# A change to a kernel

A Trainium2 kernel in raw Bass. Each change is traced through the code before it is run; then its result is given, and at the end why.

## The inputs

From the reference program:

~~~python
D_MODEL = 1024
BATCH = 1
SEQ = 512
DEPTH = 1
DEC_BATCH = 8
DEC_SEQ = 1
PAST_LEN = 2048
PAGE_SIZE = 128
D_MIX = 2 * D_MODEL
D_ATTN = D_MIX // 2
D_SSM = D_MIX - D_ATTN
MLA_HEADS = 8
QK_NOPE = 128
QK_ROPE = 64
V_HEAD = D_ATTN // MLA_HEADS
Q_RANK = 384
KV_RANK = 256
ROPE_THETA = 10000.0
SOFTMAX_SCALE = (QK_NOPE + QK_ROPE) ** -0.5
SSD_HEADDIM = 64
SSD_HEADS = D_SSM // SSD_HEADDIM
SSD_GROUPS = 2
HEADS_PER_GROUP = SSD_HEADS // SSD_GROUPS
D_STATE = 128
CONV_W = 4
CONV_DIM = D_SSM + 2 * SSD_GROUPS * D_STATE
CHUNK = 128
Q_BLOCK = 128
EPS = 1e-6
NEG_BIG = -1e30
SPLIT_POINTS = (Q_RANK,
                Q_RANK + KV_RANK,
                Q_RANK + KV_RANK + QK_ROPE,
                Q_RANK + KV_RANK + QK_ROPE + D_ATTN,
                Q_RANK + KV_RANK + QK_ROPE + D_ATTN + D_SSM,
                Q_RANK + KV_RANK + QK_ROPE + D_ATTN + D_SSM + CONV_DIM)
D_IN_PROJ = SPLIT_POINTS[-1] + SSD_HEADS
kernel_name = 'hymba_mla_ssd_decode_step'
~~~

The reference program's inputs, by name, type and shape:

~~~text
x_prompt: float32 [1, 512, 1024]
x_sample: float32 [8, 1, 1024]
cache_ckv: float32 [1, 160, 128, 256]
cache_krope: float32 [1, 160, 128, 64]
state_conv: float32 [1, 8, 3, 1536]
state_ssm: float32 [1, 8, 16, 64, 128]
page_table: int32 [8, 16]
norm_pre: float32 [1, 1024]
w_in: float32 [1, 1024, 4304]
q_a_norm: float32 [1, 384]
w_q_b: float32 [1, 384, 1536]
kv_a_norm: float32 [1, 256]
w_uk: float32 [1, 256, 8, 128]
w_uv: float32 [1, 256, 8, 128]
conv_w: float32 [1, 4, 1536]
conv_b: float32 [1, 1536]
dt_bias: float32 [1, 16]
a_log: float32 [1, 16]
d_skip: float32 [1, 16]
ssm_norm: float32 [1, 1024]
w_out: float32 [1, 2048, 1024]
norm_post: float32 [1, 1024]
~~~

## The kernel

This version passes the check below. Parts that the changes do not touch are left out, as marked.

~~~python
import concourse.bass as bass
from concourse import mybir
from contextlib import ExitStack
F = mybir.dt.float32
R = mybir.dt.float32r
I32 = mybir.dt.int32
ALU = mybir.AluOpType
ACT = mybir.ActivationFunctionType
AX = mybir.AxisListType
P = 128
D = 1024
NT, NB = 512, 8
TT = NT + NB
HALF = TT // 2
KD = D // P
H, NOPE, ROPE, VH = 8, 128, 64, 128
QR, KVR = 384, 256
SH, HD, GR, NS = 16, 64, 2, 128
CH, NCH = 128, 4
XT = 12
# ... lines 21 to 30 left out
NIN = 40
UNIT0, _u = [], 0
for _it in ITEMS:
    UNIT0.append(_u)
    _u += {"in": 2, "qb": 4, "out": 0 if _it[-1] == 0 else 2}[_it[0]]
# ... lines 36 to 43 stand in the diff
T_E0, T_E1, T_RQ, T_RK = range(4)
NORM_TILES = [8, 3, 2, 4, 4, 8]
# ... lines 46 to 55 left out
XI = {}
for _i, _it in enumerate(ITEMS[:NIN]):
    if _it[0] == "in" and TILES[_it[1]][0] in "zx":
        (ZT if TILES[_it[1]][0] == "z" else XI)[TILES[_it[1]][1]] = _i
TB = TT * 4
A_, B_, C_, D_, K_ = 0, 16 * TB, 32 * TB, 44 * TB, 56 * TB
F_ = K_ + 4 * TB
G_ = F_ + 24576
H_ = G_ + 36864
def build(nc, a):
    ctx = ExitStack()
    BASE = (nc.sbuf_base + 63) // 64 * 64
    def at(name, shape, dt, off):
        return nc.alloc_sbuf_tensor_at(name, shape, dt, offset=BASE + off).ap()
    def sem(name):
        return ctx.enter_context(nc.semaphore(name))
# ... lines 72 to 75 left out
    w_uk = at("w_uk", [P, H, 2, NOPE], F, A_ + 4 * TB)
    w_uv = [at("w_uv0", [P, 2, 512], F, C_ + 8 * TB), at("w_uv1", [P, 2, 512], F, A_ + 29184)]
    mix_lo = at("mix_lo", [P, 16, TT], R, A_)
    z = at("z", [P, 16, TT], F, B_)
    mix_hi = at("mix_hi", [P, 16, TT], R, B_)
# ... lines 81 to 92 left out
    w_ukT = at("w_ukT", [P, H, KVR], F, B_ + 12 * TB)
    xbc = at("xbc", [P, XT, TT], F, C_)
# ... lines 95 to 98 left out
    xraw = at("xraw", [P, KD, TT], F, D_)
# ... lines 100 to 106 left out
    bcs = at("bcs", [P, 4, NB, NS], F, F_)
    hring = at("hring", [P, 2, 8, NS], F, F_ + 16384)
# ... lines 109 to 111 left out
    btok = at("btok", [P, NCH, GR, NS], F, G_ + 16384)
# ... lines 113 to 115 left out
    v = at("v", [P, NCH, H * VH], F, G_)
# ... lines 117 to 119 left out
    r_pre = at("r_pre", [P, TT], F, H_)
# ... lines 121 to 123 left out
    sqs = at("sqs", [P, TT], F, H_ + 5 * TB)
# ... lines 125 to 129 left out
    for name, shape in (("cm", [P, 5, P]), ("cols", [P, NCOL]), ("rows", [P, 2, SH]), ("qlp", [P, 2, NB, 32]),
                        ("qrl", [P, NB, 32]), ("qru", [P, NB, 32]), ("ckbc", [P, 2, KVR]), ("olT", [P, 2, 2, P]),
                        ("xlast", [P, XT, 11]), ("dtt", [P, 80]), ("nacum", [P, 64]), ("toend", [P, 64]),
                        ("ealast", [P, 64]), ("nmh", [P, 2, NPAGE + 1]), ("alpha", [P, NSTEP]), ("rs", [P, NSTEP]), ("lsum", [P, 2]), ("epsc", [P, 1]), ("nmx", [P, 8]),
# ... lines 134 to 137 left out
        small[name] = at(name, shape, F, o)
        if name == "qlp":
# ... lines 140 to 145 stand in the diff
            gq = at("gq", [P, 8, NB], F, o + 512)
            gsum = at("gsum", [P, GR, NB], F, o + 768)
# ... lines 148 to 154 left out
    def col(c):
        return cols[:, c:c + 1]
# ... lines 157 to 160 left out
    bc_dram = nc.dram_tensor("bc_dram", [4 * NB, NS], F, kind="Internal").ap()
    s_const = sem("const_loaded")
    s_x = [sem(f"x_loaded{k}") for k in range(4)]
    s_wl = [sem(f"w_loaded{s}") for s in range(2)]
    s_uk = sem("w_ukT_loaded")
    s_pt = sem("page_table_loaded")
    s_pl = [sem(f"page_loaded{s}") for s in range(4)]
    s_out = sem("stored")
    s_acd, s_dsd, s_bcd = sem("acum_in_dram"), sem("dts_in_dram"), sem("bc_in_dram")
    s_ea, s_dx, s_bcs, s_sts = sem("ea_loaded"), sem("dx_loaded"), sem("bcs_loaded"), sem("conv_state_loaded")
    s_ssm, s_xr, s_cv = sem("final_state_stored"), sem("x_reloaded"), sem("conv_tail_stored")
    s_acb = [sem(f"acb_loaded{s}") for s in range(6)]
    s_hl = [sem(f"state_loaded{s}") for s in range(2)]
    s_hst = [sem(f"state_stored{s}") for s in range(2)]
    s_kv = [sem(f"w_uv_loaded{s}") for s in range(2)]
    a_xhi, a_whi, a_sq, a_rt = sem("xw_hi_done"), sem("w_hi_done"), sem("squares_done"), sem("roots_done")
    a_qhi, a_dt, a_silu, a_tap = sem("qn_hi_done"), sem("dt_exp_done"), sem("silu_done"), sem("conv_tap_done")
    a_prob, a_ptb, a_zs = sem("sample_prob_done"), sem("ptb_copied"), sem("z_silu_done")
    a_cvs, a_bct, a_cp, a_dx = sem("conv_sample_silu"), sem("bc_t_copied"), sem("b_cb_copied"), sem("dx_exp_done")
    a_ea, a_dec, a_h, a_mhi = sem("ea_done"), sem("decay_done"), sem("state_decayed"), sem("mix_hi_done")
    a_v, a_k, a_p, a_pt = sem("v_copied"), sem("k_copied"), sem("probs_done"), sem("probs_t_copied")
    v_xlo, v_wlo, v_r, v_ev = sem("xw_lo_done"), sem("w_lo_done"), sem("norm_factor_done"), sem("projection_out")
    v_order, v_aux, v_qa, v_qlo, v_ck = sem("vector_order"), sem("aux_read"), sem("qa_scaled"), sem("qn_lo_done"), sem("ckv_done")
    v_rq, v_dt, v_conv, v_smx, v_ol = (sem("q_rope_done"), sem("dt_steps"), sem("conv_done"), sem("sample_max_done"),
# ... lines 185 to 191 stand in the diff
    p_acc, p_half, p_ss, p_aux = sem("acc_full"), sem("out_first_half_used"), sem("square_totals"), sem("aux_full")
    p_sc, p_tr, p_pv, p_pn = sem("page_scored"), sem("prob_transposed"), sem("o_lat_transposed"), sem("page_values_done")
    v_upd = sem("o_lat_updated")
    v_scaled, g_scaled, g_fin = sem("out_scaled"), sem("last_out_scaled"), sem("last_out_done")
    p_sq, p_tot, g_xe, v_gs, v_sn = sem("square_summed"), sem("group_total"), sem("x_to_end_done"), sem("sample_gated"), sem("sample_normed")
    p_x, p_b, p_cb, p_st, p_y = sem("xs_transposed"), sem("b_transposed"), sem("cb_full"), sem("state_full"), sem("y_full")
    p_bct, p_v, p_os, p_k = sem("bc_transposed"), sem("v_full"), sem("o_sample_full"), sem("k_full")
    p_s, p_pt, p_o = sem("s_full"), sem("pt_full"), sem("o_full")
    s_cols, s_rot, s_rows = sem("cols_loaded"), sem("rotations_loaded"), sem("rows_loaded")
    halves = [slice(0, HALF), slice(HALF, TT)]
    def steps(i, r=None):
        return [n for n, (item, k) in enumerate(SLOT) if item == i and r in (None, k // 8)]
    def sums(i, r):
        return [n for n, (item, k) in enumerate(VSLOT) if item == i and k // 8 == r]
    def quarters_of(h):
        todo = [(b, t) for b in (SAMPLE_SSD[h] if h < H else []) for t in range(8)]
        n = len(todo) // 4
        return [todo[n * k:n * k + n] for k in range(4)]
    def poff(qb):
        return P * qb * (qb + 1) // 2
    def toff(kb):
        return 512 * kb - P * kb * (kb - 1) // 2
    block = ctx.enter_context(nc.Block())
    @block.sync
    def _(sp):
        def load_item(i):
            it, s = ITEMS[i], i % 2
            if i >= 2:
# ... lines 220 to 235 left out
        for k in range(4):
            sp.dma_start(xraw[:, 2 * k:2 * k + 2, :], a["xT"][:, 2 * k:2 * k + 2, :]).then_inc(s_x[k], 16)
# ... lines 238 to 247 left out
        for i in range(NIN):
            if i + 2 < NIN:
# ... lines 250 to 261 stand in the diff
        sp.dma_start(a["o_tail"], a["conv_tail"]).then_inc(s_cv, 16)
# ... lines 263 to 271 left out
        def load_dxs():
            for k in range(2):
                for hh in range(2):
                    sp.dma_start(dxs[64 * hh:64 * hh + 64, k, :, :],
                                 ds_dram[k].rearrange("(t u) b -> u t b", u=2)[hh].partition_broadcast(64)).then_inc(s_dx, 16)
        def load_state(b):
            if b >= 2:
                sp.wait_ge(s_hst[b % 2], 16 * (b // 2))
# ... lines 280 to 286 stand in the diff
                sp.wait_ge(p_y, (h - 6) // 2 + 1)
# ... lines 288 to 310 left out
        sp.dma_start(bcs, bc_dram.rearrange("(k b) n -> k b n", k=4).partition_broadcast(P)).then_inc(s_bcs, 16)
# ... lines 312 to 315 left out
        for b in range(NB):
# ... lines 317 to 325 stand in the diff
        sp.dma_start(xres, a["xT"]).then_inc(s_xr, 16)
        for i in range(NIN + 2, len(ITEMS)):
# ... lines 328 to 333 left out
            sp.dma_start(a["o_y"][:, m, :], outp[:, m, :]).then_inc(s_out, 16)
        sp.wait_ge(s_ssm, 16)
        sp.wait_ge(s_cv, 16)
        sp.wait_ge(s_out, 16 * 11)
    @block.scalar
    def _(act):
        def hi(i):
            s, n = i % 2, 768 if ITEMS[i][0] == "qb" else 1024
            act.wait_ge(s_wl[s], 16 * (i // 2 + 1))
            if i >= 2 and ITEMS[i - 2][0] == "out" and ITEMS[i - 2][2] == 0:
                act.wait_ge(p_half, ITEMS[i - 2][1] + 1)
            elif i >= 2:
                act.wait_ge(p_acc, UNIT0[i - 1])
            act.activation(w_hi[s][:, 0:n], w_raw[s][:, 0:n], ACT.Copy).then_inc(a_whi, 1)
        def square(inst, j, src):
            n, width = SQ0[inst] + j, NT if inst in (3, 4) else TT
            if inst in (3, 4):
                act.wait_ge(p_st, 2 * NCH)
                if n - SQ0[3] >= 2:
                    act.wait_ge(p_sq, n - SQ0[3] - 1)
            else:
                if inst == 5:
                    act.wait_ge(p_sq, 8)
                need = SUM0[inst] + (max(j - 2, 1) if j >= 2 else 0)
                if need:
                    act.wait_ge(g_sq, need)
            dst = sq[n % 2][:, 0:width]
            if inst == 5:
                dst = dst.rearrange("p (h n) -> p h n", h=2)
            act.activation(dst, src, ACT.Square).then_inc(a_sq, 1)
        def root(inst, dst):
            for h in range(2):
                act.wait_ge(p_ss, (2 * inst if inst < 5 else 6) + h + 1)
                act.activation(dst[:, halves[h]], px[:, h, 0:HALF], ACT.Sqrt, bias=epsc, scale=1.0 / NORM_WIDTH[inst])\
                   .then_inc(a_rt, 1)
        def group_root(g, dst):
            act.wait_ge(p_tot, g + 1)
            act.activation(dst[:, 0:NT], px[:, g, :], ACT.Sqrt, bias=epsc, scale=1.0 / NORM_WIDTH[3 + g]).then_inc(a_rt, 1)
        def tap(t):
            act.wait_ge(v_ev, UNIT0[XI[t]] + 2)
            if t >= 2:
                act.wait_ge(a_silu, t - 1)
            act.activation(u[t % 2][:, 0:NT], xbc[:, t, 0:NT], ACT.Copy, scale=col(C_CW + 4 * t + 3)).then_inc(a_tap, 1)
        def silu_x(t):
            act.wait_ge(v_conv, t + 1)
            act.wait_ge(g_last, t + 1)
            act.activation(xbc[:, t, 0:NT], u[t % 2][:, 0:NT], ACT.Silu, bias=col(C_CB + t)).then_inc(a_silu, 1)
# ... lines 381 to 383 left out
        def copy_ptb(n):
# ... lines 385 to 387 left out
            act.activation(ptb[:, n % 2, :], px[:, 2, 0:P], ACT.Copy).then_inc(a_ptb, 1)
# ... lines 389 to 398 left out
        act.wait_ge(g_init, 7)
# ... lines 400 to 408 stand in the diff
                if n:
                    copy_ptb(n - 1)
                sample_exp(n)
            if i + 2 < NIN:
                hi(i + 2)
            if i == 0:
                root(0, r_pre)
            if i == 3:
                for k in range(3):
                    act.wait_ge(v_ev, 2 * k + 2)
                    square(1, k, first[:, k, :])
            if i == 5:
                root(1, r_q)
                for k in range(2):
                    act.wait_ge(v_ev, 2 * (3 + k) + 2)
                    square(2, k, first[:, 3 + k, :])
            if i == 6:
                root(2, r_kv)
# ... lines 427 to 438 stand in the diff
            if i == 17:
                for t in range(4):
                    silu_z(t)
            for t in range(1, XT + 2, 2):
                if i == XI[1] + t:
# ... lines 444 to 449 stand in the diff
            if i in (ZT[7] + 1, ZT[11] + 1):
                for t in range(4, 8) if i == ZT[7] + 1 else range(8, 12):
                    silu_z(t)
        copy_ptb(NSTEP - 1)
        for k in range(2):
            act.wait_ge(p_b, k + 1)
            act.activation(btok[:, 2 * k:2 * k + 2], px[:, k, :].rearrange("p (c g n) -> p c g n", c=2, g=2), ACT.Copy)\
               .then_inc(a_cp, 1)
        for g in range(2):
            act.wait_ge(p_cb, g + 1)
            act.activation(cbt[:, g, :], px[:, 2 + g, :], ACT.Copy).then_inc(a_cp, 1)
# ... lines 461 to 463 left out
        act.activation(xbc[:, 0:8, NT:TT], cvs[:, 0, 0:8], ACT.Silu).then_inc(a_cvs, 1)
# ... lines 465 to 470 left out
        def state_decay(b, t):
            if t == 0:
                act.wait_ge(s_hl[b % 2], 16 * (b // 2 + 1))
            act.activation(hring[:, b % 2, t, :], hring[:, b % 2, t, :], ACT.Copy, scale=dxs[:, 1, t, b:b + 1]).then_inc(a_h, 1)
# ... lines 475 to 478 left out
        act.activation(u[1][0:32, 0:P], px[0:32, 2, 0:P], ACT.Copy).then_inc(a_bct, 1)
# ... lines 480 to 482 left out
        act.activation(dxs[:, 1], dxs[:, 1], ACT.Exp).then_inc(a_dx, 1)
        def gated_square(t):
            act.wait_ge(g_gate, t + 1)
# ... lines 486 to 497 stand in the diff
        def copy_k(h):
# ... lines 499 to 501 left out
            act.activation(kn[:, h % 2, :], pm[:, 0, :], ACT.Copy).then_inc(a_k, 1)
        def exps(h, b):
            act.wait_ge(v_m, 4 * h + b + 1)
            if h >= 2:
                act.wait_ge(p_pt, 4 * (h - 1))
            i0, n, k = poff(b), P * (b + 1), 4 * (h % 2) + b
            act.activation(pr[:, h % 2, i0:i0 + n], px[:, b, 0:n], ACT.Exp, bias=nmx[:, k:k + 1], accum_out=rsum[:, k:k + 1])\
               .then_inc(a_p, 1)
        def copy_pt(h, b):
            n_ = 4 * h + b
            act.wait_ge(p_pt, n_ + 1)
            if n_ >= 4:
                act.wait_ge(p_o, n_ - 3)
            act.activation(pt[:, toff(b):toff(b) + 512 - P * b], pm[:, 1 + b % 2, 0:512 - P * b], ACT.Copy).then_inc(a_pt, 1)
        def mix_high(h):
# ... lines 517 to 548 stand in the diff
        act.wait_ge(v_sn, 1)
        act.activation(mix_hi[:, 8:16, NT:TT], gs, ACT.Copy).then_inc(a_mhi, 1)
        for i in range(NIN, len(ITEMS)):
            if i + 2 < len(ITEMS):
                hi(i + 2)
            if ITEMS[i][2] == 1:
                act.wait_ge(p_acc, UNIT0[i + 1])
                square(5, ITEMS[i][1], pm[:, UNIT0[i] % 4:UNIT0[i] % 4 + 2, 0:HALF])
        root(5, r_pre)
    @block.vector
    def _(dve):
        order = [0]
        def link(ins):
            order[0] += 1
            ins.then_inc(v_order, 1)
            dve.wait_ge(v_order, order[0])
        def lo(i):
            s, n = i % 2, 768 if ITEMS[i][0] == "qb" else 1024
            dve.wait_ge(a_whi, i + 1)
            dve.tensor_tensor(w_lo[s][:, 0:n], w_raw[s][:, 0:n], w_hi[s][:, 0:n].bitcast(F), ALU.subtract)\
               .then_inc(v_wlo, 1)
        def evac(i):
            it = ITEMS[i]
            for r in range(UNIT0[i + 1] - UNIT0[i]):
                due = [(SLOT[n], sample_max, n) for n in steps(i, r)] + [(VSLOT[n], sample_sum, n) for n in sums(i, r)]
# ... lines 574 to 578 left out
                if i == 0:
                    inverse(0, r_pre, (h,))
                dve.wait_ge(p_acc, n + 1)
                src = pm[:, n % 4, 0:HALF]
                if it[0] == "in":
                    kind, k = TILES[it[1]]
                    dst = {"qa": lambda: first[:, k, :], "c": lambda: first[:, 3 + k, :], "kd": lambda: first[:, 5, :],
                           "z": lambda: z[:, k, :], "x": lambda: xbc[:, k, :]}[kind]()
                    dve.tensor_tensor(dst[:, halves[h]], src, r_pre[:, halves[h]], ALU.mult).then_inc(v_ev, 1)
                else:
                    dve.tensor_scalar(q[:, 2 * it[1] + r // 2, halves[h]], src, SCALE, None, ALU.mult).then_inc(v_ev, 1)
        def inverse(inst, r, parts=(0, 1)):
            for h in (0,) if inst in (3, 4) else parts:
                x = r[:, 0:NT] if inst in (3, 4) else r[:, halves[h]]
                dve.wait_ge(a_rt, TOT0[inst] + h + 1)
                dve.reciprocal(x, x).then_inc(v_r, 1)
                dve.wait_ge(v_r, INV0[inst] + h + 1)
        def rope_k():
# ... lines 597 to 605 left out
            link(dve.tensor_tensor(krz[0][0:64, :], sq[0][0:64, :], sq[1][0:64, :], ALU.add))
            link(dve.tensor_tensor(krz[1][64:128, :], sq[0][64:128, :], sq[1][64:128, :], ALU.add))
        def rope_q(r):
# ... lines 609 to 616 left out
            dve.tensor_tensor(q[:, 8 + r, :], q[:, 8 + r, :], sq[0], ALU.add).then_inc(v_rq, 1)
            dve.wait_ge(v_rq, r + 1)
        def conv(t):
            dve.wait_ge(a_tap, t + 1)
            b = u[t % 2]
            for s in range(1, 4):
                last = dve.scalar_tensor_tensor(b[:, s:NT], xbc[:, t, 0:NT - s], col(C_CW + 4 * t + 3 - s), b[:, s:NT],
                                                ALU.mult, ALU.add)
# ... lines 625 to 634 left out
        def sample_sum(n):
# ... lines 636 to 640 left out
            link(dve.scalar_tensor_tensor(own, own, alpha[:, n:n + 1], rs[:, n:n + 1], ALU.mult, ALU.add))
            dve.wait_ge(p_pn, n + 1)
            dve.scalar_tensor_tensor(ckbc[:, g, :], ckbc[:, g, :], alpha[:, n:n + 1], px[:, 3, 0:KVR], ALU.mult, ALU.add)\
# ... lines 644 to 652 left out
        for k in range(KD):
            dve.wait_ge(a_xhi, k + 1)
            dve.scalar_tensor_tensor(xw_lo[:, k, :], xraw[:, k, :], col(C_PRE + k), xw_hi[:, k, :].bitcast(F),
                                     ALU.mult, ALU.subtract).then_inc(v_xlo, 1)
            if k == 0:
                lo(0)
        lo(1)
        for i in range(NIN):
            evac(i)
            if i + 2 < NIN:
                lo(i + 2)
            if i == 6:
                inverse(1, r_q)
                for k in range(3):
                    dve.tensor_tensor(first[:, k, :], first[:, k, :], r_q, ALU.mult).then_inc(v_qa, 1)
            if i == 7:
                for k in range(3):
                    dve.wait_ge(a_qhi, k + 1)
                    dve.wait_ge(v_qa, k + 1)
                    dve.scalar_tensor_tensor(qn_lo[:, k, :], first[:, k, :], col(C_QA + k), qn_hi[:, k, :].bitcast(F),
                                             ALU.mult, ALU.subtract).then_inc(v_qlo, 1)
                inverse(2, r_kv)
                for k in range(2):
                    dve.scalar_tensor_tensor(ckv[:, k, :], first[:, 3 + k, :], col(C_KV + k), r_kv,
                                             ALU.mult, ALU.mult).then_inc(v_ck, 1)
# ... lines 678 to 684 stand in the diff
                bias4 = rows[:, 0:1, :].to_broadcast([P, NCH, SH])
                link(dve.tensor_tensor(dtw[:, 0, 0:64].rearrange("p (c h) -> p c h", c=NCH),
                                       px[:, 0, 0:64].rearrange("p (c h) -> p c h", c=NCH), bias4, ALU.add))
                dve.tensor_tensor(dtw[0:NB, 0, 64:80], px[0:NB, 0, 64:80], rows[0:NB, 0, :], ALU.add).then_inc(v_aux, 1)
# ... lines 689 to 695 stand in the diff
                link(dve.reciprocal(w, w))
# ... lines 697 to 699 left out
                for c in (15, 13, 11, 9, 7, 5, 3):
                    link(dve.scalar_tensor_tensor(w, w, 1.0 / c, s2, ALU.add, ALU.mult))
                link(dve.scalar_tensor_tensor(w, w, 1.0, s1, ALU.add, ALU.mult))
                link(dve.scalar_tensor_tensor(dtt, w, 2.0, m, ALU.mult, ALU.add))
                da = dtw[:, 5, :].rearrange("p (c h) -> p c h", c=5)
# ... lines 705 to 711 stand in the diff
                link(dve.tensor_tensor(dtw[:, 1, 0:64], px[:, 1, 64:128], dtw[:, 0, 0:64], ALU.subtract))
                dve.tensor_copy(dtw[:, 2, 0:64], px[:, 1, 64:128]).then_inc(v_aux, 1)
# ... lines 714 to 727 stand in the diff
                rope_q(2 * (i - 15))
                rope_q(2 * (i - 15) + 1)
            if i == 17:
                dve.wait_ge(p_aux, X_QL)
                dve.wait_ge(g_init, 7)
                for r in range(2):
                    link(dve.tensor_copy(qlp[:, r, :, 0:H].rearrange("p b h -> p h b"),
                                         px[:, 0, 64 * r:64 * r + 64].rearrange("p (h b) -> p h b", h=H)))
                dup = px[:, 1, 0:64].rearrange("p (h b) -> p h b", h=H)
                link(dve.tensor_copy(qrl[0:64, :, 0:H].rearrange("p b h -> p h b"), dup[0:64]))
                dve.tensor_copy(qru[64:128, :, 0:H].rearrange("p b h -> p h b"), dup[64:128]).then_inc(v_aux, 1)
# ... lines 739 to 742 left out
            for t in range(XT):
                if i == XI[t | 1] + 2:
                    conv(t)
        sample_sum(NSTEP - 1)
# ... lines 747 to 749 left out
        def sample_conv():
            dve.wait_ge(s_sts, 16)
            link(dve.tensor_tensor(cvs[:, 0], xbc[:, :, NT:TT], taps[:, :, 3:4].to_broadcast(new), ALU.mult))
            for k in range(3):
                link(dve.tensor_tensor(cvs[:, 1], stS[:, :, k, :], taps[:, :, k:k + 1].to_broadcast(new), ALU.mult))
                link(dve.tensor_tensor(cvs[:, 0], cvs[:, 0], cvs[:, 1], ALU.add))
            dve.tensor_tensor(cvs[:, 0], cvs[:, 0], cols[:, C_CB:C_CB + XT].unsqueeze(2).to_broadcast(new), ALU.add)\
# ... lines 757 to 766 left out
        def state(n):
# ... lines 768 to 772 left out
            if c:
                dve.tensor_tensor(st[:, c, cs], u[0][:, 0:512], px[:, n % 2, :], ALU.add).then_inc(v_st, 1)
# ... lines 775 to 788 left out
        def y_pair(t):
            dve.wait_ge(p_y, t + 1)
            dve.wait_ge(a_ea, 1)
            k = 2 * t % 4
# ... lines 793 to 807 stand in the diff
                                     scale=1.0, scalar=0.0, op0=ALU.mult, op1=ALU.add,
                                     accum_out=ys[:, t, b:b + 1]).then_inc(v_dot, 1)
        head(0)
        head(1)
        for t in range(8):
            if t < 7:
                head(2 * t + 2)
                head(2 * t + 3)
# ... lines 816 to 842 stand in the diff
            def inverse_sum(b):
# ... lines 844 to 846 left out
            if h < H:
                for b in range(4):
# ... lines 849 to 860 stand in the diff
                link(dve.tensor_copy(b[:, NT:TT], z[:, k, NT:TT]))
# ... lines 862 to 880 stand in the diff
        link(dve.tensor_tensor(gs, gs, cols[:, C_SN:C_SN + 8].unsqueeze(2).to_broadcast([P, 8, NB]), ALU.mult))
        dve.tensor_tensor(gs.rearrange("p (g t) b -> p g t b", g=GR), gs.rearrange("p (g t) b -> p g t b", g=GR),
# ... lines 883 to 889 stand in the diff
                lo(i + 2)
            if ITEMS[i][2] == 1:
                for h in range(2):
                    n = UNIT0[i] + h
                    dve.wait_ge(a_sq, SQ0[5] + ITEMS[i][1] + 1)
                    dve.tensor_scalar(outp[:, ITEMS[i][1], halves[h]], pm[:, n % 4, 0:HALF], col(C_PN + ITEMS[i][1]), None,
                                      ALU.mult).then_inc(v_ev, 1)
        inverse(5, r_pre)
        dve.wait_ge(s_xr, 16)
        for m in range(SHARE + 1):
            if m < SHARE:
                dve.tensor_tensor(outp[:, m, :], outp[:, m, :], r_pre, ALU.mult).then_inc(v_scaled, 1)
            if m:
                dve.wait_ge(v_scaled, m)
                dve.tensor_tensor(outp[:, m - 1, :], outp[:, m - 1, :], xres[:, m - 1, :], ALU.add).then_inc(v_fin, 1)
    @block.gpsimd
    def _(pool):
# ... lines 907 to 917 left out
        def total(inst):
            for j in range(SUMS[inst]):
                pool.wait_ge(a_sq, SQ0[inst] + j + 2)
                if j == 0 and inst:
                    pool.wait_ge(p_ss, 2 * inst if inst < 5 else 6)
                if SUM0[inst] + j:
                    pool.wait_ge(g_sq, SUM0[inst] + j)
                first_in = sq[SQ0[inst] % 2] if j == 0 else sqs
                pool.tensor_tensor(sqs, first_in, sq[(SQ0[inst] + j + 1) % 2], ALU.add).then_inc(g_sq, 1)
        for inst in range(3):
            total(inst)
        for t in range(XT):
            pool.wait_ge(v_ev, UNIT0[XI[t]] + 2)
            pool.tensor_copy(xlast[:, t, :], xbc[:, t, NT - 3:TT]).then_inc(g_last, 1)
        def masked(h):
            pool.wait_ge(s_acb[h % 6], 16 * (h // 6 + 1))
            x = dec[:, h % 6, :].rearrange("p (c l) -> p c l", c=NCH)
            pool.tensor_tensor(x, x, cm[:, M_ML:M_ML + 1, :].to_broadcast([P, NCH, CH]), ALU.add).then_inc(g_acm, 1)
# ... lines 936 to 947 left out
        for t in range(8):
# ... lines 949 to 952 left out
            pool.wait_ge(a_zs, 16)
# ... lines 954 to 959 stand in the diff
                pool.tensor_scalar(x, x, rsum[:, k:k + 1], 0.0, ALU.mult, ALU.add).then_inc(g_n, 1)
        total(5)
        pool.wait_ge(s_xr, 16)
        for m in range(SHARE, 8):
            for h in range(2):
                pool.wait_ge(v_r, INV0[5] + h + 1)
                x = outp[:, m, halves[h]]
                pool.tensor_tensor(x, x, r_pre[:, halves[h]], ALU.mult).then_inc(g_scaled, 1)
                pool.wait_ge(g_scaled, 2 * (m - SHARE) + h + 1)
                pool.tensor_tensor(x, x, xres[:, m, halves[h]], ALU.add).then_inc(g_fin, 1)
    @block.tensor
    def _(pe):
        def three(out, wl, wh, xl, xh, start, stop):
            pe.matmul(out, wl, xh, start=start, stop=False)
            pe.matmul(out, wh, xl, start=False, stop=False)
            return pe.matmul(out, wh, xh, start=False, stop=stop)
        def project(i):
            it, s = ITEMS[i], i % 2
            place = {SLOT[n][1]: n for n in steps(i)}
# ... lines 979 to 981 left out
            for r in range(UNIT0[i + 1] - UNIT0[i]):
# ... lines 983 to 987 left out
                for k in range(nk):
# ... lines 989 to 1002 left out
                    if (i, 8 * r + k) in VSLOT:
                        values(VSLOT.index((i, 8 * r + k)))
                        if VSLOT.index((i, 8 * r + k)) == NPAGE:
                            o_lat_t(0)
        def norm_total(inst):
            pe.wait_ge(s_const, 16)
            pe.wait_ge(g_sq, SUM0[inst + 1])
            if inst:
                pe.wait_ge(a_rt, TOT0[inst])
            for h in range(2):
                if inst == 5:
                    pe.wait_ge(a_sq, SQ0[6])
                    pe.matmul(px[:, h, 0:HALF], cm[:, M_ONE, :], sq[(SQ0[6] - 1) % 2][:, halves[h]], start=True, stop=False)
                pe.matmul(px[:, h, 0:HALF], cm[:, M_ONE, :], sqs[:, halves[h]], start=inst != 5, stop=True).then_inc(p_ss, 1)
# ... lines 1017 to 1051 left out
        def extras(i):
# ... lines 1053 to 1056 left out
            if i == 7:
                pe.wait_ge(s_rot, 64)
                pe.wait_ge(a_rt, 6)
                for h in range(2):
# ... lines 1061 to 1083 stand in the diff
                last.then_inc(p_aux, 1)
            if i in (15, 16):
# ... lines 1086 to 1092 left out
            if i == 17:
                pe.wait_ge(v_rq, 4)
                pe.wait_ge(s_uk, 16)
                for r in range(2):
                    for h in range(H):
                        pe.matmul(px[:, 0, 64 * r + NB * h:64 * r + NB * h + NB], w_ukT[:, h, P * r:P * r + P],
                                  q[:, h, NT:TT], start=True, stop=True)
                for h in range(H):
# ... lines 1101 to 1111 left out
        for i in range(NIN):
            project(i)
            extras(i)
        prob_t(NSTEP - 1)
        values(NSTEP - 1)
        o_lat_t(1)
        pe.wait_ge(v_ol, 3)
        pe.wait_ge(a_ptb, NSTEP)
        pe.wait_ge(a_silu, XT)
        for k in range(2):
            for c in range(2 * k, 2 * k + 2):
                for g in range(2):
                    last = pe.transpose(px[:, k, 256 * (c % 2) + P * g:256 * (c % 2) + P * g + P],
                                        xbc[:, 8 + g, CH * c:CH * c + CH], cm[:, M_ID, :])
            last.then_inc(p_b, 1)
        pe.wait_ge(v_ol, 4)
        for g in range(2):
            for c in range(NCH):
                cs = slice(CH * c, CH * c + CH)
                last = pe.matmul(px[:, 2 + g, cs], xbc[:, 8 + g, cs], xbc[:, 10 + g, cs], start=True, stop=True)
            last.then_inc(p_cb, 1)
        def xs_t(n):
# ... lines 1134 to 1137 left out
            for k in range(4):
                last = pe.transpose(pm[:, n % 4, P * k:P * k + P], xbc[:, 4 * g + k, CH * c:CH * c + CH], cm[:, M_ID, :])
# ... lines 1140 to 1156 left out
        def square_sum(t):
            pe.wait_ge(a_sq, SQ0[3] + t + 1)
            last = pe.matmul(px[:, t // 4, :], cm[:, M_ONE, :], sq[(SQ0[3] + t) % 2][:, 0:NT], start=t % 4 == 0, stop=t % 4 == 3)
            last.then_inc(p_sq, 1)
            if t % 4 == 3:
                pe.wait_ge(p_sq, t + 1)
                pe.nop().then_inc(p_tot, 1)
        for t in range(8):
# ... lines 1165 to 1174 left out
                              dec[:, h % 6, CH * c:CH * c + CH], start=True, stop=True)
            for c in range(1, NCH):
# ... lines 1177 to 1184 stand in the diff
                pe.wait_ge(s_kv[0], 16)
                pe.wait_ge(v_y, 7 if n < 2 else 8)
            else:
                pe.wait_ge(s_kv[1], 16)
                pe.wait_ge(a_v, n - 3)
# ... lines 1190 to 1199 stand in the diff
                last = pe.matmul(px[:, 2, 128 + NB * h:128 + NB * h + NB], w_uv[h // 4][:, r, VH * (h % 4):VH * (h % 4) + VH],
                                 olT[:, r, :, :].rearrange("p g (j k) -> p (g j) k", j=4)[:, :, h],
# ... lines 1202 to 1242 left out
        for h in range(H):
            if h + 1 < H:
# ... lines 1245 to 1247 left out
            if h + 2 < H:
# ... lines 1249 to 1254 left out
            outs(h, 3)
# ... lines 1256 to 1262 stand in the diff
            n0 = UNIT0[i]
            pe.wait_ge(v_wlo, i + 1)
            if k2 == 1 and m == 0:
                pe.wait_ge(v_mlo, 17)
            for h in range(2):
                if k2 == 0 and m >= 2:
# ... lines 1269 to 1274 stand in the diff
                if k2 == 1:
# ... lines 1276 to 1280 left out
def laid_out(x_prompt, x_sample, cache_ckv, cache_krope, state_conv, state_ssm, page_table, norm_pre, w_in,
# ... lines 1282 to 1295 left out
    wq = w_q_b[0].reshape(QR, H, NOPE + ROPE)
# ... lines 1297 to 1300 left out
    out["w_uk"] = w_uk[0].reshape(2, P, H, NOPE).transpose(1, 2, 0, 3)
# ... lines 1302 to 1316 left out
    out["ssm_state"] = state_ssm[0].reshape(NB, 8, P, NS).transpose(0, 2, 1, 3)
# ... lines 1318 to 1366 left out
~~~

## The check

Each version is built for the chip and then run in the instruction-level simulator with its race detector on. The run must end, and the outputs must be finite and agree with the reference within bounds. A version can fail by a data race, a semaphore race, a deadlock, NaN or inf, wrong values, a read of memory that it has not written, or a refusal by the build. The simulator fills memory that was never written with NaN and refuses most reads of bytes that still belong to an earlier tile.

## Change 1, to the kernel above

~~~diff
--- before.py
+++ after.py
@@ -36,8 +36,8 @@
 UNIT0.append(_u)
 NIN_UNITS = UNIT0[NIN]
 NSTEP = 2 * NPAGE
-SLOT = [divmod(16 * 19 + 32 * n // 3, 16) for n in range(NSTEP)]
-VSLOT = [divmod(16 * 19 + 32 * (n + 1) // 3 + 5, 16) for n in range(NSTEP - 1)]
+SLOT = [divmod(16 * 19 + 3 + 32 * n // 3, 16) for n in range(NSTEP)]
+VSLOT = [divmod(min(16 * 19 + 32 * (n + 1) // 3 + 10, 16 * NIN - 1), 16) for n in range(NSTEP - 1)]
 C_PRE, C_QA, C_KV, C_CW, C_CB, C_D, C_SN, C_PN = 0, 8, 11, 13, 61, 73, 81, 89
 NCOL = 97
 M_ID, M_ONE, M_TRI, M_MQ, M_ML = range(5)
@@ -140,6 +140,7 @@
             dxs = at("dxs", [P, 2, 8, NB], F, o)
         if name == "qrl":
             prod = at("prod", [P, NS], F, o)
+            xb = at("xb", [P, NS], F, o + 512)
         if name == "qru":
             ys = at("ys", [P, 8, NB], F, o)
             gs = at("gs", [P, 8, NB], F, o + 256)
@@ -185,7 +186,9 @@
                                        sem("o_lat_read"))
     v_cs, v_xdt, v_st, v_dm, v_y = sem("conv_sample_done"), sem("xdt_done"), sem("states_done"), sem("decay_cb_done"), sem("y_done")
     v_dot = sem("sample_dots_done")
-    v_h, v_ys, v_gm, v_mlo = sem("sample_states_done"), sem("sample_y_done"), sem("ssm_normed"), sem("mix_lo_done")
+    g_xb = sem("sample_xb_done")
+    a_shi, g_h, v_dx = sem("ssm_hi_done"), sem("sample_states_done"), sem("sample_dx_done")
+    v_ys, v_gm, v_mlo = sem("sample_y_done"), sem("ssm_normed"), sem("mix_lo_done")
     v_os, v_m, v_rs, v_mix, v_fin = sem("o_sample_gated"), sem("max_done"), sem("row_sum_done"), sem("attn_gated"), sem("y_out_done")
     g_init, g_sq, g_last = sem("pool_init"), sem("squares_used"), sem("xlast_saved")
     g_acm, g_n, g_gate, g_order = sem("acum_masked"), sem("probs_normed"), sem("ssm_gated"), sem("pool_order")
@@ -250,12 +253,12 @@
                 load_item(i + 2)
             if i == 4:
                 sp.dma_start(w_ukT, a["w_ukT"]).then_inc(s_uk, 16)
-            if i == 14:
+            if i == 15:
                 sp.wait_ge(v_dt, 5)
                 sp.dma_start(ac_dram.rearrange("c h l -> (c h) l"), acT).then_inc(s_acd, 16)
                 sp.dma_start(ds_dram.rearrange("k h b -> (k h) b"), dsT).then_inc(s_dsd, 16)
                 sp.wait_ge(s_pt, 16)
-            for n in steps(i):
+            for n in steps(i + 1):
                 load_pages(n)
         sp.wait_ge(p_pv, 2)
         sp.dma_start(stS, a["conv_state"]).then_inc(s_sts, 16)
@@ -280,7 +283,7 @@
                 sp.wait_ge(v_dot, 8 * (b - 1))
             sp.dma_start(hring[:, b % 2], a["ssm_state"][b]).then_inc(s_hl[b % 2], 16)
         def store_state(b):
-            sp.wait_ge(v_h, 8 * b + 8)
+            sp.wait_ge(g_h, 8 * b + 8)
             sp.dma_start(a["o_ssms"][b], hring[:, b % 2]).then_inc(s_hst[b % 2], 16)
         def load_acb(h):
             if h >= 6:
@@ -317,9 +320,6 @@
             store_state(b)
             if b + 2 < NB:
                 load_state(b + 2)
-        for s in range(2):
-            sp.wait_ge(s_hst[s], 64)
-        sp.wait_ge(v_dot, 8 * NB)
         load_item(NIN)
         load_item(NIN + 1)
         sp.wait_ge(p_s, 4 * H)
@@ -400,9 +400,9 @@
         for k in range(KD):
             act.wait_ge(s_x[k // 2], 16)
             act.activation(xw_hi[:, k, :], xraw[:, k, :], ACT.Copy, scale=col(C_PRE + k)).then_inc(a_xhi, 1)
-            square(0, k, xraw[:, k, :])
             if k == 0:
                 hi(0)
+            square(0, k, xraw[:, k, :])
         hi(1)
         for i in range(NIN):
             for n in steps(i):
@@ -427,12 +427,12 @@
                 for k in range(3):
                     act.wait_ge(v_qa, k + 1)
                     act.activation(qn_hi[:, k, :], first[:, k, :], ACT.Copy, scale=col(C_QA + k)).then_inc(a_qhi, 1)
-            if i == 9:
+            if i == 10:
                 act.wait_ge(v_dt, 1)
                 act.activation(dtw[:, 3, :], dtw[:, 2, :], ACT.Exp).then_inc(a_dt, 1)
                 act.wait_ge(s_rows, 16)
                 act.activation(aexp, rows[:, 1, :], ACT.Exp).then_inc(a_dt, 1)
-            if i == 11:
+            if i == 12:
                 act.wait_ge(v_dt, 4)
                 act.activation(dtw[:, 3, 0:64], dtw[:, 1, 0:64], ACT.Exp).then_inc(a_dt, 1)
                 act.activation(ealast, dtw[:, 2, 0:64], ACT.Exp).then_inc(a_dt, 1)
@@ -444,6 +444,7 @@
                     for k in (t - 3, t - 2):
                         if k >= 0:
                             silu_x(k)
+                if i == XI[1] + t + 1:
                     for k in (t - 1, t):
                         if k < XT:
                             tap(k)
@@ -486,12 +487,13 @@
             square(3 + t // 4, t % 4, xbc[:, t, 0:NT])
         for h in range(2, SH):
             decays(h)
-            if h >= 4 and h % 2 == 0:
-                gated_square(h // 2 - 2)
+            if h >= 6 and h % 2 == 0:
+                gated_square(h // 2 - 3)
+        gated_square(5)
         gated_square(6)
         group_root(0, r_pre)
         gated_square(7)
-        group_root(1, u[0])
+        group_root(1, sqs)
         for n in range(8):
             act.wait_ge(p_v, n + 1)
             act.activation(v[:, n % 4, 512 * (n // 4):512 * (n // 4) + 512], pm[:, n % 4, :], ACT.Copy).then_inc(a_v, 1)
@@ -517,32 +519,30 @@
             act.wait_ge(v_mix, h + 1)
             act.activation(mix_hi[:, h, :], u[h % 2], ACT.Copy).then_inc(a_mhi, 1)
         copy_k(0)
-        for t in range(8):
-            act.wait_ge(v_gm, t + 1)
-            act.activation(mix_hi[:, 8 + t, 0:NT], xbc[:, t, 0:NT], ACT.Copy).then_inc(a_mhi, 1)
         for h in range(H + 1):
             quarters = quarters_of(h)
             if h >= 2:
                 mix_high(h - 2)
-            for b in range(3):
+            for b in range(4):
                 for seq, t in quarters[b]:
                     state_decay(seq, t)
+                if h and b == 2:
+                    copy_pt(h - 1, 0)
+                    copy_pt(h - 1, 1)
                 if h < H:
                     exps(h, b)
-            for seq, t in quarters[3]:
-                state_decay(seq, t)
-            if h:
-                copy_pt(h - 1, 0)
-                copy_pt(h - 1, 1)
-            if h < H:
-                exps(h, 3)
+                    if b == 2:
+                        act.wait_ge(v_gm, h + 1)
+                        act.activation(mix_hi[:, 8 + h, 0:NT], xbc[:, h, 0:NT], ACT.Copy).then_inc(a_shi, 1)
             if h + 1 < H:
                 copy_k(h + 1)
             if h:
                 copy_pt(h - 1, 2)
                 copy_pt(h - 1, 3)
-        hi(NIN)
-        hi(NIN + 1)
+            if h == H - 1:
+                act.wait_ge(v_dot, 8 * NB)
+                hi(NIN)
+                hi(NIN + 1)
         mix_high(H - 1)
         act.wait_ge(p_tot, 3)
         act.activation(r_pre[:, 0:GR * NB], px[:, 0, 0:GR * NB], ACT.Sqrt, bias=epsc, scale=1.0 / 512).then_inc(a_rt, 1)
@@ -678,7 +678,7 @@
             if i == 8:
                 dve.wait_ge(v_ck, 2)
                 rope_k()
-            if i == 9:
+            if i == 10:
                 dve.wait_ge(p_aux, X_DT)
                 dve.wait_ge(s_rows, 16)
                 dve.wait_ge(g_init, 7)
@@ -689,7 +689,7 @@
                 dve.wait_ge(v_aux, X_DT)
                 link(dve.tensor_scalar(dtw[:, 1, :], dtw[:, 0, :], 0.0, None, ALU.max))
                 dve.scalar_tensor_tensor(dtw[:, 2, :], dtw[:, 0, :], -1.0, dtw[:, 0, :], ALU.mult, ALU.min).then_inc(v_dt, 1)
-            if i == 10:
+            if i == 11:
                 e, w, s1, s2, m = dtw[:, 3, :], dtw[:, 4, :], dtw[:, 5, :], dtw[:, 0, :], dtw[:, 1, :]
                 dve.wait_ge(a_dt, 2)
                 link(dve.tensor_scalar(w, e, 2.0, None, ALU.add))
@@ -705,7 +705,7 @@
                 dve.scalar_tensor_tensor(da, dtt.rearrange("p (c h) -> p c h", c=5), -1.0,
                                          aexp.unsqueeze(1).to_broadcast([P, 5, SH]), ALU.mult, ALU.mult).then_inc(v_dt, 1)
                 dve.wait_ge(v_dt, 2)
-            if i == 11:
+            if i == 12:
                 dve.wait_ge(p_aux, X_AC)
                 link(dve.tensor_copy(dtw[:, 0, 0:64], px[:, 1, 0:64]))
                 dve.tensor_scalar(nacum, px[:, 1, 0:64], -1.0, None, ALU.mult).then_inc(v_dt, 1)
@@ -714,14 +714,14 @@
                 link(dve.tensor_copy(dsample[:, 0:SH], dtt[0:NB, 64:80]))
                 dve.wait_ge(v_aux, X_AC)
                 dve.tensor_copy(dsample[:, SH:2 * SH], dtw[0:NB, 5, 64:80]).then_inc(v_dt, 1)
-            if i == 12:
+            if i == 13:
                 dve.wait_ge(a_dt, 4)
                 link(dve.tensor_copy(toend, dtw[:, 3, 0:64]))
                 dve.wait_ge(p_aux, X_ACT)
                 link(dve.tensor_copy(acT, px[0:64, 2, 0:P]))
                 dve.tensor_copy(dsT, px[0:32, 2, P:P + NB]).then_inc(v_dt, 1)
                 dve.tensor_copy(cktok, px[0:NB, 3, 0:KVR]).then_inc(v_aux, 1)
-            if i == 13:
+            if i == 14:
                 dve.wait_ge(p_aux, X_CK)
                 dve.tensor_copy(ckbc, px[:, 1, :].rearrange("p (g n) -> p g n", g=2)).then_inc(v_aux, 1)
             if i in (15, 16):
@@ -793,15 +793,12 @@
             link(dve.scalar_tensor_tensor(xbc[:, t, 0:NT], xbc[:, t, 0:NT], col(C_D + t), pm[:, k, :], ALU.mult, ALU.add))
             link(dve.tensor_tensor(u[0][:, CH:NT], pm[:, k + 1, CH:NT], ea[:, t, :], ALU.mult))
             dve.tensor_tensor(xbc[:, t, CH:NT], xbc[:, t, CH:NT], u[0][:, CH:NT], ALU.add).then_inc(v_y, 1)
-        def sample_state(b, t):
+        def sample_dot(b, t):
             dve.wait_ge(s_bcs, 16)
-            dve.wait_ge(a_h, 8 * b + t + 1)
-            dve.scalar_tensor_tensor(hring[:, b % 2, t, :], bcs[:, t // 4, b, :], dxs[:, 0, t, b:b + 1],
-                                     hring[:, b % 2, t, :], ALU.mult, ALU.add).then_inc(v_h, 1)
-            if 8 * b + t:
-                dot((8 * b + t - 1) // 8, (t - 1) % 8)
+            if 8 * b + t >= 4:
+                dot((8 * b + t - 4) // 8, (t - 4) % 8)
         def dot(b, t):
-            dve.wait_ge(v_h, 8 * b + t + 1)
+            dve.wait_ge(g_h, 8 * b + t + 1)
             if 8 * b + t:
                 dve.wait_ge(v_dot, 8 * b + t)
             dve.tensor_tensor_reduce(out=prod, in0=hring[:, b % 2, t, :], in1=bcs[:, 2 + t // 4, b, :],
@@ -816,27 +813,20 @@
             y_pair(t)
         dve.wait_ge(a_cvs, 2)
         dve.wait_ge(a_dx, 1)
-        link(dve.tensor_tensor(dxs[:, 0], xbc[:, 0:8, NT:TT], dxs[:, 0], ALU.mult))
-        for inst, r in ((3, r_pre), (4, u[0])):
-            inverse(inst, r)
-            for k in range(4 * (inst - 3), 4 * (inst - 3) + 4):
-                dve.scalar_tensor_tensor(xbc[:, k, 0:NT], xbc[:, k, 0:NT], col(C_SN + k), r[:, 0:NT], ALU.mult, ALU.mult)\
-                   .then_inc(v_gm, 1)
+        dve.tensor_tensor(dxs[:, 0], xbc[:, 0:8, NT:TT], dxs[:, 0], ALU.mult).then_inc(v_dx, 1)
+        inverse(3, r_pre)
+        inverse(4, sqs)
         dve.wait_ge(p_os, 1)
         dve.tensor_tensor(z[:, 0:H, NT:TT], z[:, 0:H, NT:TT], px[:, 2, 128:192].rearrange("p (h b) -> p h b", h=H), ALU.mult)\
            .then_inc(v_os, 1)
         dve.wait_ge(p_v, 8)
-        for t in range(8):
-            dve.wait_ge(a_mhi, t + 1)
-            dve.tensor_tensor(mix_lo[:, 8 + t, 0:NT], xbc[:, t, 0:NT], mix_hi[:, 8 + t, 0:NT].bitcast(F), ALU.subtract)\
-               .then_inc(v_mlo, 1)
         def mask_max(h, b):
             dve.wait_ge(p_s, 4 * h + b + 1)
             link(dve.tensor_tensor(px[:, b, P * b:P * b + P], px[:, b, P * b:P * b + P], cm[:, M_MQ, :], ALU.add))
             dve.tensor_reduce(nmx[:, 4 * (h % 2) + b:4 * (h % 2) + b + 1], px[:, b, 0:P * (b + 1)], AX.X, ALU.max,
                               negate=True).then_inc(v_m, 1)
         def mix_low(h):
-            dve.wait_ge(a_mhi, 8 + h + 1)
+            dve.wait_ge(a_mhi, h + 1)
             dve.tensor_tensor(mix_lo[:, h, :], u[h % 2], mix_hi[:, h, :].bitcast(F), ALU.subtract).then_inc(v_mlo, 1)
         for h in range(H + 1):
             quarters = quarters_of(h)
@@ -849,12 +839,22 @@
                     mask_max(h, b)
                     if b == 0 and h >= 2:
                         mix_low(h - 2)
+                    if (h, b) == (H - 1, 0):
+                        for t in range(4, 8):
+                            dot(NB - 1, t)
+                    if b == 1:
+                        dve.scalar_tensor_tensor(xbc[:, h, 0:NT], xbc[:, h, 0:NT], col(C_SN + h), (r_pre, sqs)[h // 4][:, 0:NT],
+                                                 ALU.mult, ALU.mult).then_inc(v_gm, 1)
                     if b < 3:
                         for seq, t in quarters[b]:
-                            sample_state(seq, t)
+                            sample_dot(seq, t)
                     if b:
                         inverse_sum(b - 1)
                 inverse_sum(3)
+                dve.wait_ge(a_shi, h + 1)
+                dve.wait_ge(v_gm, h + 1)
+                dve.tensor_tensor(mix_lo[:, 8 + h, 0:NT], xbc[:, h, 0:NT], mix_hi[:, 8 + h, 0:NT].bitcast(F), ALU.subtract)\
+                   .then_inc(v_mlo, 1)
             if h >= 1:
                 k, b = h - 1, u[(h - 1) % 2]
                 dve.wait_ge(v_os, 1)
@@ -862,19 +862,20 @@
                 dve.wait_ge(p_o, 4 * h)
                 dve.tensor_tensor(b[:, 0:NT], pm[:, 3, :], z[:, k, 0:NT], ALU.mult).then_inc(v_mix, 1)
             for seq, t in quarters[3]:
-                sample_state(seq, t)
+                sample_dot(seq, t)
             if h == H - 1:
-                dot(NB - 1, 7)
                 dve.wait_ge(v_dot, 8 * NB)
                 link(dve.tensor_tensor(gs, xbc[:, 0:8, NT:TT], cols[:, C_D:C_D + 8].unsqueeze(2).to_broadcast([P, 8, NB]), ALU.mult))
                 link(dve.tensor_tensor(gs, gs, ys, ALU.add))
                 link(dve.tensor_tensor(gs, gs, z[:, 8:16, NT:TT], ALU.mult))
                 link(dve.tensor_tensor(gq, gs, gs, ALU.mult))
                 dve.tensor_reduce(gsum, gq.rearrange("p (g t) b -> p g b t", g=GR), AX.X, ALU.add).then_inc(v_gs, 1)
+                for s in range(2):
+                    dve.wait_ge(s_hst[s], 64)
+                lo(NIN)
+                lo(NIN + 1)
             if h == H:
                 mix_low(H - 2)
-        lo(NIN)
-        lo(NIN + 1)
         mix_low(H - 1)
         dve.wait_ge(a_rt, 9)
         link(dve.reciprocal(r_pre[:, 0:GR * NB], r_pre[:, 0:GR * NB]))
@@ -883,7 +884,7 @@
                           r_pre[:, 0:GR * NB].rearrange("p (g b) -> p g b", g=GR).unsqueeze(2).to_broadcast([P, GR, 4, NB]),
                           ALU.mult).then_inc(v_sn, 1)
         dve.wait_ge(v_sn, 1)
-        dve.wait_ge(a_mhi, 17)
+        dve.wait_ge(a_mhi, H + 1)
         dve.tensor_tensor(mix_lo[:, 8:16, NT:TT], gs, mix_hi[:, 8:16, NT:TT].bitcast(F), ALU.subtract).then_inc(v_mlo, 1)
         for i in range(NIN, len(ITEMS)):
             if i + 2 < len(ITEMS):
@@ -954,6 +955,18 @@
             pool.tensor_tensor(xbc[:, t, 0:NT], xbc[:, t, 0:NT], z[:, 8 + t, 0:NT], ALU.mult).then_inc(g_gate, 1)
         for h in range(H):
             for b in range(4):
+                for seq, t in quarters_of(h)[b]:
+                    if (seq, t) == (0, 0):
+                        pool.wait_ge(v_dx, 1)
+                        pool.wait_ge(s_bcs, 16)
+                    if 8 * seq + t:
+                        pool.wait_ge(g_h, 8 * seq + t)
+                    pool.tensor_scalar(xb, bcs[:, t // 4, seq, :], dxs[:, 0, t, seq:seq + 1], 0.0, ALU.mult, ALU.add)\
+                        .then_inc(g_xb, 1)
+                    pool.wait_ge(g_xb, 8 * seq + t + 1)
+                    pool.wait_ge(a_h, 8 * seq + t + 1)
+                    x = hring[:, seq % 2, t, :]
+                    pool.tensor_tensor(x, x, xb, ALU.add).then_inc(g_h, 1)
                 pool.wait_ge(v_rs, 4 * h + b + 1)
                 x = pr[:, h % 2, poff(b):poff(b) + P * (b + 1)]
                 k = 4 * (h % 2) + b
@@ -1061,23 +1074,23 @@
                     pe.matmul(px[:, h, 0:HALF], rot[:, T_E1, :], first[:, 5, halves[h]], start=True, stop=True)
                     last = pe.matmul(px[:, 2 + h, 0:HALF], rot[:, T_RK, :], first[:, 5, halves[h]], start=True, stop=True)
                 last.then_inc(p_aux, 1)
-            if i == 9:
+            if i == 10:
                 pe.wait_ge(v_aux, X_KR)
                 for c in range(NCH):
                     pe.transpose(px[:, 0, SH * c:SH * c + SH], first[0:SH, 5, CH * c:CH * c + CH], cm[0:SH, M_ID, 0:SH])
                 pe.transpose(px[0:NB, 0, 64:80], first[0:SH, 5, NT:TT], cm[0:SH, M_ID, 0:SH]).then_inc(p_aux, 1)
-            if i == 11:
+            if i == 12:
                 pe.wait_ge(v_dt, 2)
                 pe.matmul(px[:, 1, 0:64], cm[:, M_TRI, :], dtw[:, 5, 0:64], start=True, stop=True)
                 pe.matmul(px[:, 1, 64:128], cm[:, M_ONE, :], dtw[:, 5, 0:64], start=True, stop=True).then_inc(p_aux, 1)
-            if i == 12:
+            if i == 13:
                 pe.wait_ge(v_dt, 4)
                 pe.transpose(px[0:64, 2, 0:P], dtw[:, 0, 0:64], cm[:, M_ID, :])
                 pe.transpose(px[0:32, 2, P:P + NB], dsample, cm[0:NB, M_ID, 0:NB])
                 for r in range(2):
                     last = pe.transpose(px[0:NB, 3, P * r:P * r + P], ckv[:, r, NT:TT], cm[:, M_ID, :])
                 last.then_inc(p_aux, 1)
-            if i == 13:
+            if i == 14:
                 pe.wait_ge(v_aux, X_ACT)
                 for g in range(2):
                     last = pe.matmul(px[:, 1, KVR * g:KVR * g + KVR], sel[:, g, :], cktok, start=True, stop=True)
@@ -1177,8 +1190,8 @@
                 last = pe.matmul(pm[:, k + 1, CH * c:CH * c + CH], st[:, c - 1, P * t:P * t + P],
                                  xbc[:, 10 + g, CH * c:CH * c + CH], start=True, stop=True)
             last.then_inc(p_y, 1)
-            if t >= 2:
-                square_sum(t - 2)
+            if t >= 3:
+                square_sum(t - 3)
         for n in range(8):
             k, c = n // 4, n % 4
             if n < 4:
@@ -1190,10 +1203,8 @@
             for r in range(2):
                 last = pe.matmul(pm[:, c, :], ckv[:, r, P * c:P * c + P], w_uv[k][:, r, :], start=r == 0, stop=r == 1)
             last.then_inc(p_v, 1)
-            if n == 1:
-                square_sum(6)
-            if n == 3:
-                square_sum(7)
+            if n in (0, 1, 3):
+                square_sum((5, 6, None, 7)[n])
         pe.wait_ge(a_bct, 1)
         for h in range(H):
             for r in range(2):
@@ -1256,7 +1267,7 @@
         pe.wait_ge(v_gs, 1)
         pe.wait_ge(a_p, 4 * H)
         pe.matmul(px[:, 0, 0:GR * NB], cm[:, M_ONE, :], gsum.rearrange("p g b -> p (g b)"), start=True, stop=True).then_inc(p_tot, 1)
-        pe.wait_ge(v_mlo, 16)
+        pe.wait_ge(v_mlo, 15)
         pe.wait_ge(v_mix, H)
         for i in range(NIN, len(ITEMS)):
             s, (_, m, k2) = i % 2, ITEMS[i]
@@ -1269,6 +1280,8 @@
                     pe.wait_ge(v_ev, n0 + h - 3)
                     pe.wait_ge(a_sq, SQ0[5] + m - 1)
                 for k in range(8):
+                    if (m, k2, k) == (0, 0, 7):
+                        pe.wait_ge(v_mlo, 16)
                     c = slice(P * k, P * k + P)
                     last = three(pm[:, (n0 + h) % 4, 0:HALF], w_lo[s][:, c], w_hi[s][:, c], mix_lo[:, 8 * k2 + k, halves[h]],
                                  mix_hi[:, 8 * k2 + k, halves[h]], k2 == 0 and k == 0, k2 == 1 and k == 7)
~~~

### Trace

1. Hunks in order.
- SLOT/VSLOT: score slots +3, value slots +5, capped at 16·NIN−1.
- `xb` at qrl's offset +512.
- Semaphores: `v_h` goes; `g_xb`, `a_shi`, `g_h`, `v_dx` arrive.
- sp: dt store moves to item 15, pages load one item early, `store_state` waits `g_h`, the `s_hst`/`v_dot` waits before `load_item(NIN)` go.
- act: square(0) after hi(0); dt stages +1 item; tap +1 item; gated_square later; group 1 root in `sqs`; ssm mix_hi inside the head loop on `a_shi`; copy_pt before exps(h,2); hi(NIN) at h=7.
- vector: dt stages +1; state update leaves; dots lag 4; norm and mix_lo per head; lo(NIN) at h=7.
- pool: state update through xb.
- pe: dt stages +1; square_sum later; v_mlo 15, then 16.

2. Slots. With NCH·... unneeded, NPAGE is 16 if PAST_LEN/PAGE_SIZE sets it, so NSTEP=32. SLOT(0)=307 (item 19, k=3); SLOT(31)=304+3+330=637 (item 39, k=13). VSLOT(29)=634; VSLOT(30)=min(644,639)=639. No duplicate. VSLOT(n) is SLOT(n+1)+7, and SLOT gaps are 10 or 11, so score n+1, values n, score n+2 keep their order; at the end 637 precedes 639. Act runs `copy_ptb(n - 1)` before `sample_exp(n)`, so copy_ptb(30) comes at step 31, before values(30). The exact places of prob_t are left out.

3. Pages. `steps(i + 1)` at i=18 loads item 19's, at i=38 item 39's; steps(40) is empty, so every page is loaded once. `s_pt` is waited at i=15, before 18. A ring of four would need values(n−4), about 25 slots before SLOT(n), so an early issue does not wait on a later item. load_pages' own waits are left out.

4. The dt chain. v_dt: item 10 gives 1, item 11 gives 2, item 12 gives 3 and 4, item 13 gives 5. Act at 10 waits 1 and gives a_dt 2; vector at 11 waits 2; PE at 12 waits v_dt 2; act at 12 waits 4; vector at 13 waits a_dt 4; sp at 15 waits v_dt 5. All uses end at item 14, before the extras of 15. The chain is shifted whole.

5. Taps. For pair (t−1,t), tap runs at XI[1]+t+1, and vector conv at `XI[t | 1] + 2`, the same item if x items are contiguous. silu of t−3 and t−2 runs at XI[1]+t, so `a_silu, t - 1` is met, and their conv ran at XI[1]+t−1. At t=11 the tap item holds 10 and 11, and t=13 only does the silus. Consistent.

6. Squares. Act: h=6,8,10,12,14 give 0..4, then 5, 6, root 0, 7, root 1. PE: t=3..7 gives 0..4, then n=0: 5, n=1: 6, n=3: 7. square(6) needs p_sq 5, which square_sum(4) at t=7 gives; square(7) needs 6, given at n=0. Root 0 needs square_sum(3) at t=6. PE at n=4 waits `a_v` 1, which act gives after root 1, which needs n=3. No cycle.

7. Is `sqs` safe as the group 1 root? Pool's totals 0 to 2 ended long before. The next writer is total(5), behind a_sq of the out items, hence behind p_acc and v_mlo, after vector's last read at h=7. r_pre is read to h=3, rewritten only after p_tot 3. Overlays of H_+5·TB are left out.

8. xb and operands. qrl is 8·32·4=1024 bytes, prod takes 0..512, xb 512..1024: it fits. Pool's tensor_scalar has SBUF operands only and the form already used with rsum. The Trainium skill's GPSIMD page warns that consecutive Pool instructions are no barrier, but here `g_xb` is waited before the add, and the next xb write waits `g_h, 8 * seq + t`. dxs[:,0] is written under v_dx, and pool waits it before (0,0); later iterations follow on the same queue.

9. Pool against vector. Pool does quarter b of head h after v_rs 4h+b, which is inverse_sum(b−1), issued after vector's quarter b dots. Can vector wait on a pool quarter that waits on vector? dot runs on n−4. With one or two sequences per head a quarter is 2 or 4 entries, so n−4 lies in an earlier quarter: no cycle. Three sequences would give 6 and a deadlock; SAMPLE_SSD is left out.

10. The last dots at (7,0): dot(7,4..7) need v_dot 60, so head 7 must hold no sequence. Again the table decides and is left out; nothing printed contradicts an empty head 7. Their g_h 64 then comes from pool (6,3) or earlier, after v_rs already raised. State ring: load(b) waits v_dot 8(b−1), i.e. dots of b−2 done, reached at sample_dot(b−1,3), before decay of b is required.

11. Act in a head. copy_pt(h−1,0..1) now precede exps(h,2). They need p_pt of head h−1, which rests on pool's normalisation of h−1; that rests on exps(h−1,3) and decay quarter 3 of h−1, both earlier on act. exps(h,2) does not feed them by any printed line. At b=2 act waits v_gm h+1, issued by vector at b=1 after mask_max(h,1), which precedes its waits for exps(h,2). `a_shi` comes before exps(h,3), which vector's inverse_sum(3) awaits.

12. Removed waits before load_item(NIN). bcs is 16384 bytes and hring 8192: 24576, exactly six 4096-byte weight buffers. sp has passed `g_h` 64 from store_state(7), so pool has finished bcs rows 0,1 (the first 8192 bytes); dots read rows 2,3 (8192..16384), and `hi` waits v_dot 64; `lo` waits v_dot 64 and s_hst 64 on both, which frees hring. If the layout is raw, hi, lo in that order, each overwrite has its guard. The w_* declarations are left out.

13. Late waits for a cycle: vector at h=7 does lo(NIN) after p_o 28 and v_mix 8's forerunner; act reaches hi(NIN) after copy_pt(6,3), needing no later vector work than v_dot 64. hi needs s_wl from a load that sp issues after store 7. At h=8 copy_pt(7,0..1) still runs, since `if h and b == 2` does not test H. No cycle.

14. Correction to step 13: vector at h=7 raises v_mix 7, not 8; act's mix_high(6) at h=8 needs 7, so it holds.

15. Counts. a_mhi now counts heads: mix_low waits h+1, and the final copy is number 9 = H+1. v_mlo: eight ssm, then mix_low(6) is the 15th, mix_low(7) the 16th, the sample the 17th. PE reads tile 7 first at (0,0,7), behind 16; k2=1 waits 17. mix_lo 14..15 overlay w_uv1 (29184..33280), guarded by p_v 8 and p_os.

16. Does keeping xbc live clash? xbc tiles 0..7 lie below w_uv0 at C_+8·TB, and gs read the same tiles at h=7 before the change. xres's place is left out.

17. Weighing: no printed line yields a fault. The riskiest access is the early weight load over bcs, closed by `sp.wait_ge(g_h, 8 * b + 8)` with hi's v_dot and lo's s_hst waits; the chief doubt is SAMPLE_SSD, where a full head 7 would hang. The forecast is a pass.

Verdict before the run: it passes the check (chance of passing: 71 in 100).

### Result

The version passed the check.

## Why change 1 passed

A near version was refused by the build:

~~~text
ValueError: I-287: Engine Pool is invalid for TensorScalarPtr instruction. Must be DVE. A scalar_tensor_tensor runs only on the Vector engine (DVE), and the compiler refuses the program. Use nc.vector.scalar_tensor_tensor
  line 1362, in kernel: build(nc, a).close()
  line 903, in build: @block.gpsimd
  line 961, in _: pool.scalar_tensor_tensor(x, bcs[:, t // 4, seq, :], dxs[:, 0, t, seq:seq + 1], x, ALU.mult, ALU.add)\
~~~

From that version to this one (the hunks that bear on the fault; 6 others are left out):

~~~diff
--- before.py
+++ after.py
@@ -141,4 +141,5 @@
         if name == "qrl":
             prod = at("prod", [P, NS], F, o)
+            xb = at("xb", [P, NS], F, o + 512)
         if name == "qru":
             ys = at("ys", [P, 8, NB], F, o)
@@ -186,4 +187,5 @@
     v_cs, v_xdt, v_st, v_dm, v_y = sem("conv_sample_done"), sem("xdt_done"), sem("states_done"), sem("decay_cb_done"), sem("y_done")
     v_dot = sem("sample_dots_done")
+    g_xb = sem("sample_xb_done")
     a_shi, g_h, v_dx = sem("ssm_hi_done"), sem("sample_states_done"), sem("sample_dx_done")
     v_ys, v_gm, v_mlo = sem("sample_y_done"), sem("ssm_normed"), sem("mix_lo_done")
@@ -957,8 +960,12 @@
                         pool.wait_ge(v_dx, 1)
                         pool.wait_ge(s_bcs, 16)
+                    if 8 * seq + t:
+                        pool.wait_ge(g_h, 8 * seq + t)
+                    pool.tensor_scalar(xb, bcs[:, t // 4, seq, :], dxs[:, 0, t, seq:seq + 1], 0.0, ALU.mult, ALU.add)\
+                        .then_inc(g_xb, 1)
+                    pool.wait_ge(g_xb, 8 * seq + t + 1)
                     pool.wait_ge(a_h, 8 * seq + t + 1)
                     x = hring[:, seq % 2, t, :]
-                    pool.scalar_tensor_tensor(x, bcs[:, t // 4, seq, :], dxs[:, 0, t, seq:seq + 1], x, ALU.mult, ALU.add)\
-                        .then_inc(g_h, 1)
+                    pool.tensor_tensor(x, x, xb, ALU.add).then_inc(g_h, 1)
                 pool.wait_ge(v_rs, 4 * h + b + 1)
                 x = pr[:, h % 2, poff(b):poff(b) + P * (b + 1)]
~~~

The easiest place to break was the state update's move to Pool. The rule, from the message: "A scalar_tensor_tensor runs only on the Vector engine (DVE)". The near version issued `pool.scalar_tensor_tensor(x, bcs[:, t // 4, seq, :], dxs[:, 0, t, seq:seq + 1], x, ALU.mult, ALU.add)` and was refused as "Engine Pool is invalid for TensorScalarPtr instruction". The passing version splits it into `pool.tensor_scalar(xb, ...)` and `pool.tensor_tensor(x, x, xb, ALU.add)`. Both forms already stand on Pool in the kernel before the change, with `rsum[:, k:k + 1]` as the scalar and in the norm totals.

The split needs a scratch and two orderings. `xb` holds 128·4 = 512 bytes at qrl's offset +512, beside the 512 of `prod`, inside qrl's 1024. `pool.wait_ge(g_xb, 8 * seq + t + 1)` puts the product before the add, and `pool.wait_ge(g_h, 8 * seq + t)` keeps the next product off `xb` until the add is done. `v_dx` comes after Vector's y_pair waits on `p_y`, so Pool's first write to `xb` comes late. The skill page on GPSIMD warns only about cores reading another core's partitions; here both operands start at partition 0. What happens without those waits was not run.

On a chip. No chip run of this version is shown, and a pass in the simulator leaves that open.

The trace in hindsight. The forecast was right. Step 8 decided it: operand form and the two waits; it did not say when qrl's last reader ends, which `pool.wait_ge(v_dx, 1)` covers.

Step 4 is false in "All uses end at item 14": sp sends `acT` and `dsT` under item 15, as the same step says.

Step 13 is false in "needing no later vector work than v_dot 64": act must first pass `exps(7, 3)`, which waits v_m 32, and v_gm 8; Vector issues both after the dots of (7, 0). They precede its p_o 28 wait, so no cycle. Its "v_mix 8's forerunner" was put right in step 14 as v_mix 7.

Step 9 is false in "issued after vector's quarter b dots" for b = 0 and b = 3: Vector issues quarter 0's dots after `inverse_sum(3)` of the head before, and quarter 3's dots after `inverse_sum(2)` and `inverse_sum(3)` of the same head. Pool's wait comes sooner there, so the finding of no cycle stands.

Steps 3, 7, 9, 10, 11, 12 and 16 lean on left-out lines. The pass settles the SAMPLE_SSD doubt in the simulator.

To carry over. When a fused update moves from Vector to Pool, check that Pool accepts that instruction, then that any scratch of the split is free and ordered both before its read and before its next write.
